# A change to a kernel

A Trainium2 kernel in raw Bass for eight cores. Each change is traced through the code before it is run; then its result is given, and at the end why.

## The inputs

From the reference program:

~~~python
D_MODEL = 1024
BATCH = 4
SEQ = 4096
DEPTH = 1
N_META = 16
MIX_WIDTH = D_MODEL
ATTN_WIDTH = MIX_WIDTH // 2
POOL_WIDTH = MIX_WIDTH - ATTN_WIDTH
ATTN_HEADS = 4
ATTN_VDIM = ATTN_WIDTH // ATTN_HEADS
ATTN_QKDIM = ATTN_VDIM // 2
POOL_WINDOWS = (2, 4, 8, 16)
POOL_GROUPS = len(POOL_WINDOWS)
POOL_GDIM = POOL_WIDTH // POOL_GROUPS
N_EXPERTS = 16
EC_CAPACITY_FACTOR = 2
D_FF_EXPERT = 2816
Q_BLOCK = 128
EPS = 1e-6
IN_WIDTH = 4 * ATTN_HEADS * ATTN_QKDIM + ATTN_WIDTH + POOL_WIDTH
def setup_inputs(seed: int = 0) -> dict:
    key = jax.random.key(seed)
    ks = jax.random.split(key, 16)
    f32 = jnp.float32
    nrm = lambda k, s, sc: jax.random.normal(k, s, f32) * sc
    return {
        "x": jax.random.normal(ks[0], (BATCH, SEQ, D_MODEL), f32),
        "meta_tokens": nrm(ks[1], (N_META, D_MODEL), 1.0),
        "g_mix": 1.0 + nrm(ks[2], (DEPTH, D_MODEL), 0.02),
        "w_in": nrm(ks[3], (DEPTH, D_MODEL, IN_WIDTH), D_MODEL ** -0.5),
        "lam_vecs": nrm(ks[4], (DEPTH, 4, ATTN_QKDIM), 0.1),
        "subln_gain": 1.0 + nrm(ks[5], (DEPTH, ATTN_VDIM), 0.02),
        "pool_w": nrm(ks[6], (DEPTH, POOL_GROUPS, POOL_GDIM, POOL_GDIM), POOL_GDIM ** -0.5),
        "pool_scale": 1.0 + nrm(ks[7], (DEPTH, POOL_WIDTH), 0.02),
        "w_o": nrm(ks[8], (DEPTH, MIX_WIDTH, D_MODEL), MIX_WIDTH ** -0.5),
        "g_ffn": 1.0 + nrm(ks[9], (DEPTH, D_MODEL), 0.02),
        "router_w": nrm(ks[10], (DEPTH, D_MODEL, N_EXPERTS), D_MODEL ** -0.5),
        "w_gate": nrm(ks[11], (DEPTH, N_EXPERTS, D_MODEL, D_FF_EXPERT), D_MODEL ** -0.5),
        "w_up": nrm(ks[12], (DEPTH, N_EXPERTS, D_MODEL, D_FF_EXPERT), D_MODEL ** -0.5),
        "w_down": nrm(ks[13], (DEPTH, N_EXPERTS, D_FF_EXPERT, D_MODEL), D_FF_EXPERT ** -0.5),
        "g_final": 1.0 + nrm(ks[14], (D_MODEL,), 0.02),
    }
~~~

## The kernel

This version passes the check below. Parts that the changes do not touch are left out, as marked.

~~~python
from contextlib import ExitStack
import math
import numpy as np
import ml_dtypes
import concourse.bass as bass
import concourse.mybir as mybir
from concourse.bass_utils import run_bass_kernel_spmd
F32 = mybir.dt.float32
BF16 = mybir.dt.bfloat16
I32 = mybir.dt.int32
ALU = mybir.AluOpType
AF = mybir.ActivationFunctionType
AX = mybir.AxisListType
D = 1024
L = 4112
NT = 33
LP = NT * 128
NE = 16
CAP = 514
FF = 2816
NF = FF // 128
NP = NF // 2
EPS = 1e-6
LAM_INIT = 0.2
SLOT_TILES = [(2, 128), (130, 128), (258, 128), (386, 128), (0, 2)]
NBLK = 33
RING, NSTG = 14, 6
TOTAL = NE * NBLK
STEPS = 88
HALF_BITS = 13
SEG = 4 * 128 + 16
WINDOWS = (2, 4, 8, 16)
CH = 384
NCH = LP // CH
QB = 3
NTO = 16
NXT = 4
HORD = (3, 0, 2, 1)
NPT, NTMP, AV_GAP = 7, 4, 2
CAST_LAG = 9
NACC = 3
class Eng:
    def __init__(self, nc, e):
        self.nc = nc
        self.e = e
        self.passed = {}
    def wait_ge(self, sem, v):
        if v > self.passed.get(sem.num, 0):
            self.passed[sem.num] = v
            self.e.wait_ge(sem, v)
class Sems:
    def __init__(self, nc):
        self.nc = nc
        self.by = {}
    def __getitem__(self, name):
        if name not in self.by:
            self.by[name] = self.nc.alloc_semaphore(name="s_" + name)
        return self.by[name]
def slope(h):
    return 2.0 ** (-2.0 * (h + 1))
# ... lines 61 to 75 left out
    before, inside, after = [], [], []
# ... lines 77 to 93 left out
def exp_order(items):
    todo, out = list(items), []
    while todo:
        k = 1 if len(todo) > 1 and todo[0][0] == "d" and todo[1][0] != "d" else 0
        out.append(todo.pop(k))
        if k:
            out.append(todo.pop(0))
    return out
TILE_STEPS = [("aT", 1, 300, 0), ("aE", 1, 0, 0.4), ("w0", 1, 1024, 0), ("w1", 1, 1024, 0), ("w2", 1, 1024, 0), ("w3", 1, 1024, 0),
# ... lines 103 to 106 left out
DRAIN_STEPS = ["aT", "aE", "w0", "w1", "w2", "w3", "h0", "w4", "w5", "t0", "w6", "t1", "w7", "e0", "h1", "l0", "sq", "l1", "t2", "t3", "e1", "n2"]
DRAIN_NEXT = [("aT", "l2"), ("aE", "l3"), ("w1", "mx"), ("w2", "ex"), ("w4", "sm")]
DRAIN = 100
UNIT_COST = (1.2, 1.2, 1.1, 1.05)
def drain_tiles(slots, a):
    order = []
    for i in range(QB):
        g = NT - QB + i
        for what in DRAIN_STEPS:
            order.append((g, what))
            if i:
                order += [(g - 1, y) for x, y in DRAIN_NEXT if x == what]
    order += [(NT - 1, y) for x, y in DRAIN_NEXT]
    for k, x in enumerate(order):
        slots[a + 13 + k]["tile"].append(x)
# ... lines 122 to 219 left out
    ex, i = divmod(b, NBLK)
# ... lines 221 to 249 left out
def build():
    nc = bass.Bass("TRN2", target_bir_lowering=False)
    S = Sems(nc)
    def din(name, shape, dt=F32):
        return nc.dram_tensor(name, list(shape), dt, kind="ExternalInput").ap()
# ... lines 255 to 278 left out
    validm_d = din("validm", [128, NT])
    vm1_d = din("validm1", [128, NT])
    corr_d = din("pool_corr", [128, 4, 16])
    same_d = din("same_expert", [128, 128])
    sel_d = din("sel", [128, NE])
    orow_d = din("out_rows", [128, NTO], I32)
    out = nc.dram_tensor("out", [128 * NTO, D], F32, kind="ExternalOutput").ap()
    hsum = nc.dram_tensor("hsum", [LP, D], F32, kind="Internal").ap()
    n2d = nc.dram_tensor("n2d", [LP, D], BF16, kind="Internal").ap()
    pTd = nc.dram_tensor("pTd", [512, LP], BF16, kind="Internal").ap()
    pTd_v = pTd.rearrange("(g p) t -> p g t", p=128)
    w_o_v = w_o.rearrange("(c p) n -> p c n", p=128)
    p_order, p_at = proj_units()
# ... lines 292 to 298 left out
    d_of = {i: p for p, i in d_at.items()}
# ... lines 300 to 302 left out
    with ExitStack() as g_:
        def sb(name, shape, dt=F32, es=g_):
            return es.enter_context(nc.sbuf_tensor("sb_" + name, list(shape), dt))
        def ps(name, shape, dt=F32, es=g_):
            return es.enter_context(nc.psum_tensor("ps_" + name, list(shape), dt))
# ... lines 308 to 321 left out
        epsc = sb("epsc", [128, 1])
# ... lines 323 to 327 left out
        P = ps("P", [128, 8, 512])
# ... lines 329 to 337 left out
        with s1:
            KT = sb("KT", [128, 4, LP], BF16, s1)
            QT = sb("QT", [128, 4, LP], BF16, s1)
            Vx = sb("Vx", [128, NT * 520], BF16, s1)
            V = Vx[:].rearrange("p (j h d) -> p j h d", j=NT, h=4)
# ... lines 343 to 345 left out
            with ExitStack() as sa:
# ... lines 347 to 351 left out
                UB = [sb(f"UB{i}", [128, 400], F32, sa) for i in range(6)]
# ... lines 353 to 362 left out
            with ExitStack() as sq_:
                PT = [sb(f"PT{i}", [128, 2, CH], BF16, sq_) for i in range(NPT)]
                tmp = [sb(f"tmp{i}", [128, 2, CH], F32, sq_) for i in range(NTMP)]
                acc = [sb(f"acc{i}", [128, 2, 387], F32, sq_) for i in range(NACC)]
                QZ = [sb(f"QZ{i}", [128, 4, 2, CH], BF16, sq_) for i in range(2)]
# ... lines 368 to 385 left out
        SC = [P[:, 0:2, :], P[:, 2:4, :]]
        OA = P[:, 4:6, :]
        M0, M1 = P[:, 6, :], P[:, 7, :]
        def logits(g):
            return (P[:, 0, :] if g >= NT - QB else M1)[:, 0:NE]
# ... lines 391 to 395 left out
        NCONST = 16 * len(const_loads)
# ... lines 397 to 408 left out
        B = [P[:, i, :] for i in range(8)]
# ... lines 410 to 415 left out
        OH = [sb(f"OH{i}", [128, 3, 128], BF16) for i in range(4)]
        idxv = sb("idxv", [128, 5, 5])
        idxf = sb("idxf", [128, 5])
        idxi = [sb(f"idxi{i}", [128, 5], I32) for i in range(3)]
        gat = [sb(f"gat{i}", [128, 5]) for i in range(3)]
        xg = sb("xg", [128, 5, D], BF16)
        xgT = [sb(f"xgT{i}", [128, 8, 516], BF16) for i in range(2)]
        hidT = sb("hidT", [128, NF, 516], BF16)
        stg = [sb(f"stg{i}", [128, 2048]) for i in range(NSTG)]
        Wr = [sb(f"Wr{i}", [128, 2048], BF16) for i in range(RING)]
        sg = [sb(f"sg{i}", [128, 257]) for i in range(2)]
        yt = [sb(f"yt{i}", [128, D]) for i in range(5)]
        yl = sb("yl", [128, 144])
        NFB = 2 * NSTG
        fb = [stg[i // 2][:, (i % 2) * D:(i % 2 + 1) * D] for i in range(NFB)]
        gfin = sb("gfin", [128, D])
        orow = sb("orow", [128, NTO], I32)
        sqf = Wr[0][:, 0:D]
        ssq3 = sb("ssq3", [128, NTO])
        rstd3 = sb("rstd3", [128, NTO])
        EV = {"act": "evA", "dve": "evD"}
        NEVA = max(n for (k, by, n) in p_at.values() if by == "act")
        NEVD = max(n for (k, by, n) in p_at.values() if by == "dve")
        PRJ = NCH * 15
        def xbank(ex, k):
            return B[(6 * ex + k) % 8]
        def cast_done(E, b):
            sem, n = cast_at[b]
            E.wait_ge(S[sem], n)
        def block_free(E, b):
            ex, i = divmod(b, NBLK)
            if i < 22:
                sem = "ud" if (i % 4 >= 2 if i < 20 else i == 21) else "gd"
                E.wait_ge(S[sem], 44 * ex + (8 * (i // 4) + 8 if i < 20 else 44))
            elif i < 32:
                E.wait_ge(S["wd"], 10 * ex + i - 21)
            else:
                E.wait_ge(S["dn"], 8 * (ex + 1))
        def cast_block(E, e, b, copy):
            E.wait_ge(S["d_w%d" % (b % NSTG)], 16 * (b // NSTG + 1))
            if b >= RING:
                block_free(E, b - RING)
            copy(Wr[b % RING][:], stg[b % NSTG][:]).then_inc(S[cast_at[b][0]], 1)
        def tokens_end(E):
            E.wait_ge(S["aff"], NT)
            E.wait_ge(S["lge"], NT)
            E.wait_ge(S["lgd"], NT)
            E.wait_ge(S["d_h1s"], 16 * NT)
            E.wait_ge(S["d_n2"], 16 * NT)
        def first_pass_end(E):
            E.wait_ge(S["prj"], PRJ)
            E.wait_ge(S["poolmm"], 4 * NCH)
            E.wait_ge(S["evA"], NEVA)
            E.wait_ge(S["evD"], NEVD)
            E.wait_ge(S["pooled"], 4 * NCH)
        def score_free(E, t):
            if t >= 2:
                p = order_s[t - 2]
                if p in d_at:
                    E.wait_ge(S["bi"], d_at[p] + 1)
                else:
                    E.wait_ge(S["ex"], e_at[p] + 1)
        def sync_program(e):
            E = Eng(nc, e)
            def load_x(g):
                if g >= NXT:
                    E.wait_ge(S["nt"], g - NXT + 1)
                e.dma_start(out=xt[g % NXT][:], in_=hx[g * 128:(g + 1) * 128, :]).then_inc(S["d_xt%d" % (g % NXT)], 16)
            def pool_rows_out(c):
                t0 = max(0, c * CH - 8)
                o0 = t0 - (c * CH - 8)
                n = CH + 8 if c == NCH - 1 else CH
                E.wait_ge(S["evA"], p_at[(c, "P", 3)][2])
                E.wait_ge(S["pz"], 9)
                e.dma_start(out=pTd_v[:, :, t0:t0 + n - o0], in_=pTc[c % 2][:, :, o0:n]).then_inc(S["d_ps%d" % (c % 2)], 16)
# ... lines 491 to 495 left out
            def load_w(i):
                if i >= 4:
                    E.wait_ge(S["wcA" if i % 2 else "wcD"], (i - 4) // 2 + 1)
                e.dma_start(out=stgA[i % 4], in_=w_in[i]).then_inc(S["d_ws%d" % (i % 4)], 16)
# ... lines 500 to 524 left out
            for sl in slots_:
                for g, what in sl["tile"]:
# ... lines 527 to 537 left out
                    elif what == "h1":
                        E.wait_ge(S["h1a"], 2 * g + 2)
                        e.dma_start(out=hsum[g * 128:(g + 1) * 128, :], in_=h1t).then_inc(S["d_h1s"], 16)
                    elif what == "n2":
                        E.wait_ge(S["n2b"], g + 1)
                        e.dma_start(out=n2d[g * 128:(g + 1) * 128, :], in_=n2b[:]).then_inc(S["d_n2"], 16)
            tokens_end(E)
            e.dma_start(out=gfin[:], in_=gfin_rep_d).then_inc(S["d_gf"], 16)
            e.dma_start(out=orow[:], in_=orow_d).then_inc(S["d_gf"], 16)
            for b in range(TOTAL):
                if b >= NSTG:
                    cast_done(E, b - NSTG)
                e.dma_start(out=stg[b % NSTG][:], in_=w_blk[b]).then_inc(S["d_w%d" % (b % NSTG)], 16)
            for j in range(NTO):
                E.wait_ge(S["of"], j + 1)
                e.dma_start(out=out[j * 128:(j + 1) * 128, :], in_=fb[j % NFB]).then_inc(S["d_of%d" % (j % NFB)], 16)
            for i in range(NFB):
                E.wait_ge(S["d_of%d" % i], 16 * ((NTO - 1 - i) // NFB + 1))
        def pool_program(e):
            E = Eng(nc, e)
            roots = [0]
            def root(to, frm, eps, done):
                n = frm.shape[1]
                e.tensor_scalar(out=to, in0=frm, scalar1=eps, scalar2=None, op0=ALU.add).then_inc(S["rt0"], 1)
                roots[0] += 1
                E.wait_ge(S["rt0"], roots[0])
                e.tensor_tensor(out=to, in0=to, in1=mhalf[:, 0:n], op=ALU.pow).then_inc(done, 1)
            def rows_scale(g):
                E.wait_ge(S["sqA"], g + 1)
                root(rstdA[:, g:g + 1], ssqA[:, g:g + 1], D * EPS, S["rsA"])
            e.memset(epsc[:], EPS).then_inc(S["pz"], 1)
            e.memset(mhalf[:], -0.5).then_inc(S["pz"], 1)
            for i in range(6):
# ... lines 571 to 584 left out
            def queries(c):
                if c >= 2:
                    E.wait_ge(S["sc"], chunk_end[c - 2])
                for m in range(2):
                    rows = slice(64 * m, 64 * m + 64)
                    e.tensor_copy(out=QZ[c % 2][rows, :, m, :], in_=QT[rows, :, c * CH:(c + 1) * CH]).then_inc(S["qz"], 1)
                    E.wait_ge(S["qz"], 2 * c + m + 1)
# ... lines 592 to 607 left out
            tokens_end(E)
            e.memset(xg[:], 0.0).then_inc(S["mz"], 1)
            e.memset(hidT[:], 0.0).then_inc(S["mz"], 1)
            e.memset(yl[:], 0.0).then_inc(S["mz"], 1)
            E.wait_ge(S["mz"], 3)
            def gather(ex):
                E.wait_ge(S["idx"], ex + 1)
                for st, (s0, ns) in enumerate(SLOT_TILES):
                    if ex:
                        E.wait_ge(S["tr3"], (ex - 1) * 5 + st + 1)
                    e.indirect_dma_start(
                        out=xg[0:ns, st, :], out_offset=None, in_=n2d,
                        in_offset=bass.IndirectOffsetOnAxis(ap=idxi[ex % 3][0:ns, st:st + 1], axis=0),
                    ).then_inc(S["d_g%d" % st], 16)
            def scatter(ex, st, ns):
                e.indirect_dma_start(
                    out=hsum,
                    out_offset=bass.IndirectOffsetOnAxis(ap=idxi[ex % 3][0:ns, st:st + 1], axis=0),
                    in_=yt[st][0:ns, :], in_offset=None, compute_op=ALU.add,
                ).then_inc(S["d_s%d" % st], 16)
            gather(0)
            for ex in range(NE):
                if ex + 1 < NE:
                    gather(ex + 1)
                for st in range(5):
                    E.wait_ge(S["d_s%d" % st], 16 * ex)
                for st, (s0, ns) in enumerate(SLOT_TILES[:4]):
                    E.wait_ge(S["yvA" if st % 2 else "yvD"], 4 * ex + 2 + st // 2 + 1)
                    scatter(ex, st, ns)
                E.wait_ge(S["yvL"], 2 * ex + 2)
                scatter(ex, 4, 2)
            for st in range(5):
                E.wait_ge(S["d_s%d" % st], 16 * NE)
            cast_done(E, TOTAL - 1)
            cast_done(E, TOTAL - 2)
            E.wait_ge(S["d_gf"], 32)
            for j in range(NTO):
                if j >= NFB:
                    E.wait_ge(S["d_of%d" % (j % NFB)], 16 * (j // NFB))
                e.indirect_dma_start(
                    out=fb[j % NFB], out_offset=None, in_=hsum,
                    in_offset=bass.IndirectOffsetOnAxis(ap=orow[:, j:j + 1], axis=0),
                ).then_inc(S["d_hf%d" % (j % NFB)], 16)
        def tensor_program(e):
            E = Eng(nc, e)
            E.wait_ge(S["d_early"], 32)
            def norm_transposes(g):
                bt = (M0, M1)[g % 2].bitcast(BF16).rearrange("p (c n) -> p c n", c=8)
                E.wait_ge(S["nt"], g + 1)
                if g >= 2:
                    E.wait_ge(S["nT"], g - 1)
                for cc in range(8):
                    i = e.transpose(out=bt[:, cc, :], in_=nt[g % 2][:, cc * 128:(cc + 1) * 128], identity=identb[:])
                i.then_inc(S["tr"], 1)
            def unit_bank(u):
                k = p_at[u][0]
                if k >= 6:
                    _, by, n = p_at[p_order[k - 6]]
                    E.wait_ge(S[EV[by]], n)
                return P[:, k % 6, :]
            def pool_products(c):
                for gi in range(4):
                    to = unit_bank((c, "P", gi))
                    E.wait_ge(S["pooled"], 4 * c + gi + 1)
                    e.matmul(to[:, 0:CH], lhsT=pw_b[:, gi, :], rhs=pooled[gi][:], start=True, stop=True).then_inc(S["poolmm"], 1)
# ... lines 673 to 798 left out
            def slots(ex, k, to):
                K = 11 * ex + k
                E.wait_ge(S["bld"], K + 1)
                for jj in range(3):
                    j = 3 * k + jj
                    i = e.matmul(to[:, 0:25], lhsT=OH[K % 4][:, jj, :], rhs=R5[ex % 2][:, j, :, :].rearrange("p a v -> p (a v)"),
                                 start=j == 0, stop=j == NT - 1)
                i.then_inc(S["cmm"], 1)
            def rows_transposed(ex, st, to):
                bt = to[:].bitcast(BF16).rearrange("p (c n) -> p c n", c=8)
                E.wait_ge(S["d_g%d" % st], 16 * (ex + 1))
                if st:
                    E.wait_ge(S["xgT"], 5 * ex + st)
                for cc in range(8):
                    i = e.transpose(out=bt[:, cc, :], in_=xg[:, st, cc * 128:(cc + 1) * 128], identity=identb[:, :])
                i.then_inc(S["tr3"], 1)
# ... lines 815 to 880 left out
            def last_slots(ex):
                E.wait_ge(S["lc"], ex + 1)
                for half in range(2):
                    E.wait_ge(S["yvA"], 4 * ex + 1 + 2 * half)
                    for c4 in range(4):
                        col = (4 * half + c4) * 2
                        i = e.transpose(out=xbank(ex + 1, 4 if half else 7)[:, c4 * 128:(c4 + 1) * 128], in_=yl[:, col:col + 128], identity=identf[:])
                    i.then_inc(S["lt"], 1)
# ... lines 889 to 918 left out
        def vector_program(e):
            E = Eng(nc, e)
            def norm(g):
                E.wait_ge(S["sqA"], g + 1)
                E.wait_ge(S["d_xt%d" % (g % NXT)], 16 * (g // NXT + 1))
                E.wait_ge(S["rsA"], g + 1)
                if g >= 2:
                    E.wait_ge(S["tr"], g - 1)
                e.scalar_tensor_tensor(out=nt[g % 2][:], in0=xt[g % NXT][:], scalar=rstdA[:, g:g + 1], in1=gmix[:], op0=ALU.mult, op1=ALU.mult).then_inc(S["nt"], 1)
# ... lines 928 to 968 left out
            def weight(i):
                E.wait_ge(S["d_ws%d" % (i % 4)], 16 * (i // 4 + 1))
                src = stgA[i % 4].rearrange("p (c n) -> p c n", c=8)
                if i in (0, 4):
                    src = stgA[i % 4].rearrange("p (c h d) -> p c h d", c=8, h=4)
                e.tensor_copy(out=wcasts[i], in_=src).then_inc(S["wcD"], 1)
# ... lines 975 to 982 left out
            def lambdas():
                E.wait_ge(S["d_const"], NCONST)
                lam4 = lam_rep.rearrange("p (i w k) -> p i w k", i=2, w=2)
                e.tensor_tensor(out=lamt[:], in0=lam4[:, :, 0, :], in1=lam4[:, :, 1, :], op=ALU.mult).then_inc(S["lam"], 1)
                E.wait_ge(S["lam"], 1)
                e.tensor_reduce(out=lam2[:], in_=lamt[:], axis=AX.X, op=ALU.add).then_inc(S["lam"], 1)
                e.tensor_copy(out=pw_b[:], in_=pw_f).then_inc(S["pwb"], 1)
            def gains():
                E.wait_ge(S["lamx"], 1)
                e.tensor_tensor(out=neglam[:], in0=lam2[:, 1:2], in1=lam2[:, 0:1], op=ALU.subtract).then_inc(S["lam"], 1)
                E.wait_ge(S["lam"], 3)
                e.tensor_scalar(out=neglam[:], in0=neglam[:], scalar1=-LAM_INIT, scalar2=None, op0=ALU.add).then_inc(S["lam"], 1)
                e.tensor_scalar(out=subln[:], in0=subln[:], scalar1=(1.0 - LAM_INIT) * math.sqrt(128.0), scalar2=None, op0=ALU.mult).then_inc(S["lam"], 1)
                for cc in range(8):
                    e.tensor_scalar(out=rw_g[:, cc, :], in0=rw_f[:, cc, :], scalar1=gffn_col[:, cc:cc + 1], scalar2=32.0, op0=ALU.mult, op1=ALU.mult).then_inc(S["rwg"], 1)
# ... lines 998 to 1032 left out
            def phase_end(k):
                ph = phases[k]
                u = sum(1 for x in unit_phase if x < k)
                A = acc[u % NACC]
# ... lines 1037 to 1207 left out
            def ranks(a, b, n):
                E.wait_ge(S["rt"], n)
                e.scalar_tensor_tensor(out=pos[:, a:b, :], in0=msk[:, a:b, :], scalar=-1001.0, in1=pos[:, a:b, :], op0=ALU.mult, op1=ALU.add).then_inc(S["rt"], 1)
                E.wait_ge(S["rt"], n + 1)
                e.tensor_tensor(out=pos[:, a:b, :], in0=pos[:, a:b, :], in1=basep[:, a:b].unsqueeze(2).to_broadcast([128, b - a, NT]), op=ALU.add).then_inc(S["rt"], 1)
# ... lines 1213 to 1227 left out
            def slot_places(ex):
                n = 2 + 13 * ex + 5
                pe = pos[:, ex, :]
                E.wait_ge(S["vp"], n)
                e.tensor_scalar(out=pb5[:], in0=pe, scalar1=128.0, scalar2=None, op0=ALU.is_ge).then_inc(S["vp"], 1)
                for i in range(2, 6):
                    E.wait_ge(S["vp"], n + i - 1)
                    e.scalar_tensor_tensor(out=pb5[:], in0=pe, scalar=128.0 * i, in1=pb5[:], op0=ALU.is_ge, op1=ALU.add).then_inc(S["vp"], 1)
                E.wait_ge(S["vp"], n + 5)
                if ex:
                    E.wait_ge(S["bld"], 11 * ex)
                e.scalar_tensor_tensor(out=pa[:], in0=pb5[:], scalar=-128.0, in1=pe, op0=ALU.mult, op1=ALU.add).then_inc(S["vp"], 1)
            def slot_values(ex):
                n = 2 + 13 * ex + 11
                E.wait_ge(S["vp"], n)
                e.tensor_tensor(out=eqb[:], in0=iota_s[:, 0:5].unsqueeze(1).to_broadcast([128, NT, 5]),
                                in1=pb5[:].unsqueeze(2).to_broadcast([128, NT, 5]), op=ALU.is_equal).then_inc(S["vp"], 1)
                E.wait_ge(S["vp"], n + 1)
                if ex >= 2:
                    E.wait_ge(S["cmm"], 11 * (ex - 1))
                e.tensor_tensor(out=R5[ex % 2][:], in0=eqb[:].unsqueeze(3).to_broadcast([128, NT, 5, 5]),
                                in1=vals[:].unsqueeze(2).to_broadcast([128, NT, 5, 5]), op=ALU.mult).then_inc(S["vp"], 1)
            def slot_rows(ex, k):
                K = 11 * ex + k
                E.wait_ge(S["vp"], 2 + 13 * ex + 13)
                if K >= 4:
                    E.wait_ge(S["cmm"], K - 3)
                e.tensor_tensor(out=OH[K % 4][:], in0=iota_s[:].unsqueeze(1).to_broadcast([128, 3, 128]),
                                in1=pa[:, 3 * k:3 * k + 3].unsqueeze(2).to_broadcast([128, 3, 128]), op=ALU.is_equal).then_inc(S["bld"], 1)
            def rows_and_gates(ex, frm):
                par = ex % 3
                E.wait_ge(S["cmm"], 11 * (ex + 1))
                if ex:
                    E.wait_ge(S["gt"], 3 * ex)
                e.tensor_copy(out=idxv[:], in_=frm[:, 0:25].rearrange("p (a v) -> p a v", a=5)).then_inc(S["idxv"], 1)
                E.wait_ge(S["idxv"], ex + 1)
                e.scalar_tensor_tensor(out=idxf[:], in0=idxv[:, :, 0], scalar=64.0, in1=idxv[:, :, 1], op0=ALU.mult, op1=ALU.add).then_inc(S["gt"], 1)
                E.wait_ge(S["gt"], 3 * ex + 1)
                if ex >= 3:
                    for st in range(5):
                        E.wait_ge(S["d_s%d" % st], 16 * (ex - 2))
                e.tensor_scalar(out=idxi[par][:], in0=idxf[:], scalar1=0.25, scalar2=None, op0=ALU.add).then_inc(S["idx"], 1)
                e.tensor_tensor(out=gat[par][:], in0=idxv[:, :, 2], in1=idxv[:, :, 3], op=ALU.add).then_inc(S["gt"], 1)
                E.wait_ge(S["gt"], 3 * ex + 2)
                e.tensor_tensor(out=gat[par][:], in0=gat[par][:], in1=idxv[:, :, 4], op=ALU.add).then_inc(S["gt"], 1)
            def rows_in(ex, st, frm):
                s0, ns = SLOT_TILES[st]
                bt = frm[:].bitcast(BF16).rearrange("p (c n) -> p c n", c=8)
                E.wait_ge(S["tr3"], ex * 5 + st + 1)
                if ex >= 2:
                    E.wait_ge(S["ud"], 44 * (ex - 1))
                e.tensor_tensor(out=xgT[ex % 2][:, :, s0:s0 + ns], in0=bt[:, :, 0:ns], in1=gffn_col[:, :].unsqueeze(2).to_broadcast([128, 8, ns]), op=ALU.mult).then_inc(S["xgT"], 1)
            def rows_out(ex, half):
                for st in (0, 2):
                    s0, ns = SLOT_TILES[st]
                    E.wait_ge(S["dn"], 8 * ex + 4 * half + st + 1)
                    if ex:
                        E.wait_ge(S["d_s%d" % st], 16 * ex)
                    e.tensor_scalar(out=yt[st][0:ns, 512 * half:512 * (half + 1)], in0=xbank(ex, 4 + 5 * half + st)[0:ns, 0:512], scalar1=gat[ex % 3][0:ns, st:st + 1], scalar2=None,
                                    op0=ALU.mult).then_inc(S["yvD"], 1)
            def last_slots_copied(ex):
                E.wait_ge(S["dl"], ex + 1)
                if ex:
                    E.wait_ge(S["lt"], 2 * ex)
                e.tensor_copy(out=yl[:, 0:16], in_=xbank(ex, 8)[:, 0:16]).then_inc(S["lc"], 1)
            def last_slots_out(ex):
                for half in range(2):
                    E.wait_ge(S["lt"], 2 * ex + half + 1)
                    if ex:
                        E.wait_ge(S["d_s4"], 16 * ex)
                    e.tensor_scalar(out=yt[4][0:2, 512 * half:512 * (half + 1)], in0=xbank(ex + 1, 4 if half else 7)[0:2, 0:512], scalar1=gat[ex % 3][0:2, 4:5], scalar2=None,
                                    op0=ALU.mult).then_inc(S["yvL"], 1)
            def weights(ex, step):
                b = cast_due.get(("castD", ex * STEPS + step))
                if b is not None:
                    cast_block(E, e, b, lambda o, i: e.tensor_copy(out=o, in_=i))
# ... lines 1304 to 1314 left out
            for ex in range(NE):
                nxt = ex + 1 < NE
                for pl in range(44):
                    p = 44 * ex + pl
                    f, half = divmod(pl, 2)
                    E.wait_ge(S["sil"], p + 1)
                    E.wait_ge(S["ud"], p + 1)
                    e.tensor_tensor(out=hidT[:, f, half * 257:half * 257 + 257], in0=sg[p % 2][:, :], in1=xbank(ex, 2 * (pl % 2) + 1)[:, 0:257], op=ALU.mult).then_inc(S["hid"], 1)
                    weights(ex, pl)
                    if ex and pl == 4:
                        last_slots_out(ex - 1)
                    if nxt:
# ... lines 1327 to 1330 left out
                        elif pl == 2:
                            slot_values(ex + 1)
                        if 3 <= pl < 14:
                            slot_rows(ex + 1, pl - 3)
                        elif pl == 18:
                            rows_and_gates(ex + 1, xbank(ex, 5))
                        elif pl in (31, 34, 37, 40, 43):
                            rows_in(ex + 1, (pl - 31) // 3, xbank(ex, 6))
                E.wait_ge(S["gt"], 3 * (ex + 1))
                for n in range(44):
                    weights(ex, 44 + n)
                    if n == 21:
                        rows_out(ex, 0)
                last_slots_copied(ex)
                rows_out(ex, 1)
            last_slots_out(NE - 1)
            E.wait_ge(S["d_gf"], 32)
            for j in range(NTO):
                E.wait_ge(S["rs3"], j + 1)
                E.wait_ge(S["d_hf%d" % (j % NFB)], 16 * (j // NFB + 1))
                e.scalar_tensor_tensor(out=fb[j % NFB], in0=fb[j % NFB], scalar=rstd3[:, j:j + 1], in1=gfin[:], op0=ALU.mult, op1=ALU.mult).then_inc(S["of"], 1)
        def scalar_program(e):
            E = Eng(nc, e)
            def square(g):
                E.wait_ge(S["d_xt%d" % (g % NXT)], 16 * (g // NXT + 1))
                if g >= 2:
                    E.wait_ge(S["tr"], g - 1)
                e.activation(out=nt[g % 2][:], in_=xt[g % NXT][:], func=AF.Square, accum_out=ssqA[:, g:g + 1]).then_inc(S["sqA"], 1)
            def norm_rows_in(g):
                c = g // QB
                E.wait_ge(S["tr"], g + 1)
                if c >= 2:
                    E.wait_ge(S["prj"], 15 * (c - 1))
                e.activation(out=nT[c % 2][:, :, (g % QB) * 128:(g % QB + 1) * 128], in_=(M0, M1)[g % 2].bitcast(BF16).rearrange("p (c n) -> p c n", c=8),
                             func=AF.Copy).then_inc(S["nT"], 1)
            def weight(i):
                E.wait_ge(S["d_ws%d" % (i % 4)], 16 * (i // 4 + 1))
                src = stgA[i % 4].rearrange("p (c n) -> p c n", c=8)
                dst = wvu[:, :, 768:1024] if i == 3 else wvu[:, :, 256:512]
                if i in (1, 5):
                    src = stgA[i % 4].rearrange("p (c h d) -> p c h d", c=8, h=4)
                    dst = wkq[:, :, i // 4, :, 1, :]
                e.activation(out=dst, in_=src, func=AF.Copy).then_inc(S["wcA"], 1)
            def pool_out(c):
                for gi in range(4):
                    k, by, n = p_at[(c, "P", gi)]
                    E.wait_ge(S["poolmm"], 4 * c + gi + 1)
                    if c >= 2:
                        E.wait_ge(S["d_ps%d" % (c % 2)], 16 * (c // 2))
                    e.activation(out=pTc[c % 2][:, gi, 0:CH], in_=P[:, k % 6, 0:CH], func=AF.Copy, scale=pscale_col[:, gi:gi + 1]).then_inc(S["evA"], 1)
            square(0)
            square(1)
# ... lines 1383 to 1388 left out
            for c in range(NCH):
# ... lines 1390 to 1392 left out
                for h in range(4):
                    k = p_at[(c, "K", h)][0]
                    E.wait_ge(S["prj"], 15 * c + h + 1)
                    e.activation(out=KT[:, h, c * CH:(c + 1) * CH], in_=P[:, k % 6, 0:CH], func=AF.Copy).then_inc(S["evA"], 1)
                if nxt:
                    norm_rows_in(3 * c + 3)
# ... lines 1399 to 1401 left out
                if c == 1:
                    E.wait_ge(S["lam"], 2)
                    e.activation(out=lam2[:], in_=lam2[:], func=AF.Exp).then_inc(S["lamx"], 1)
                    E.wait_ge(S["d_const"], NCONST)
                    e.activation(out=qexp[:], in_=qexp[:], func=AF.Exp).then_inc(S["qf"], 1)
                if c:
                    pool_out(c - 1)
# ... lines 1409 to 1413 left out
                for h in range(4):
                    k = p_at[(c, "Q", h)][0]
                    E.wait_ge(S["prj"], 15 * c + 8 + h + 1)
                    if c == 7 and h == 3:
                        E.wait_ge(S["pwb"], 1)
                        E.wait_ge(S["lam"], 1)
                    e.activation(out=QT[:, h, c * CH:(c + 1) * CH], in_=P[:, k % 6, 0:CH], func=AF.Copy, scale=0.125).then_inc(S["evA"], 1)
                if nxt:
                    norm_rows_in(3 * c + 5)
                for ti in range(QB):
                    k = p_at[(c, "V", ti)][0]
                    E.wait_ge(S["prj"], 15 * c + 12 + ti + 1)
                    if c == 0 and ti == 0:
                        E.wait_ge(S["wcA"], 4)
                        E.wait_ge(S["wcD"], 4)
                    e.activation(out=V[:, QB * c + ti, :, 0:128], in_=P[:, k % 6, :].rearrange("p (h d) -> p h d", h=4), func=AF.Copy).then_inc(S["evA"], 1)
            pool_out(NCH - 1)
            E.wait_ge(S["prj"], PRJ)
            E.wait_ge(S["d_const"], NCONST)
            wide = False
            for t, sl in enumerate(slots_):
                for a in sl["E"]:
# ... lines 1436 to 1442 left out
                    if p["kind"] == "d":
                        k = d_at[order_e[a]]
                        E.wait_ge(S["bi"], k + 1)
                        if p["h"]:
                            e.activation(out=PT[a % NPT][:, :, cols], in_=tmp[k % NTMP][:, :, cols], func=AF.Exp, bias=bias).then_inc(S["ex"], 1)
                        else:
                            e.activation(out=PT[a % NPT][:, :, cols], in_=tmp[k % NTMP][:, :, cols], func=AF.Exp).then_inc(S["ex"], 1)
                    else:
                        E.wait_ge(S["sc"], ts + 1)
                        e.activation(out=PT[a % NPT][:, :, cols], in_=SC[ts % 2][:, :, cols], func=AF.Exp, bias=bias).then_inc(S["ex"], 1)
                for g, what in sl["tile"]:
                    if what == "ex":
# ... lines 1455 to 1459 left out
                        if g:
                            E.wait_ge(S["aff"], g)
                        e.activation(out=lg[:], in_=logits(g), func=AF.Exp, scale=rstd2[:], bias=mx[:], accum_out=se[:]).then_inc(S["lge"], 1)
            tokens_end(E)
            def convert(b):
                cast_block(E, e, b, lambda o, i: e.activation(out=o, in_=i, func=AF.Copy))
            def rows_out(ex, half):
                E.wait_ge(S["gt"], 3 * (ex + 1))
                for st in (1, 3):
                    s0, ns = SLOT_TILES[st]
                    E.wait_ge(S["dn"], 8 * ex + 4 * half + st + 1)
                    if ex:
                        E.wait_ge(S["d_s%d" % st], 16 * ex)
                    e.activation(out=yt[st][:, 512 * half:512 * (half + 1)], in_=xbank(ex, 4 + 5 * half + st)[:, 0:512], func=AF.Copy, scale=gat[ex % 3][:, st:st + 1]).then_inc(S["yvA"], 1)
            def weights(ex, step):
                b = cast_due.get(("castA", ex * STEPS + step))
                if b is not None:
                    convert(b)
            for b in range(RING):
                convert(b)
            for ex in range(NE):
                for pl in range(44):
                    p = 44 * ex + pl
                    E.wait_ge(S["gd"], p + 1)
                    if p >= 2:
                        E.wait_ge(S["hid"], p - 1)
                    e.activation(out=sg[p % 2][:, :], in_=xbank(ex, 2 * (pl % 2))[:, 0:257], func=AF.Silu).then_inc(S["sil"], 1)
                    weights(ex, pl)
                for n in range(44):
                    weights(ex, 44 + n)
                    if n == 21:
                        rows_out(ex, 0)
                rows_out(ex, 1)
            for j in range(NTO):
                E.wait_ge(S["d_hf%d" % (j % NFB)], 16 * (j // NFB + 1))
                if j:
                    E.wait_ge(S["rm3"], j)
                e.activation(out=sqf, in_=fb[j % NFB], func=AF.Square, accum_out=ssq3[:, j:j + 1]).then_inc(S["rm3"], 1)
                E.wait_ge(S["rm3"], j + 1)
                e.activation(out=rstd3[:, j:j + 1], in_=ssq3[:, j:j + 1], func=AF.Ln, bias=epsc[:], scale=1.0 / D).then_inc(S["rl3"], 1)
                E.wait_ge(S["rl3"], j + 1)
                e.activation(out=rstd3[:, j:j + 1], in_=rstd3[:, j:j + 1], func=AF.Exp, scale=-0.5).then_inc(S["rs3"], 1)
        with nc.Block() as block:
            @block.tensor
            def _(e):
                tensor_program(e)
            @block.vector
            def _(e):
                vector_program(e)
            @block.scalar
            def _(e):
                scalar_program(e)
            @block.gpsimd
            def _(e):
                pool_program(e)
            @block.sync
            def _(e):
                sync_program(e)
# ... lines 1518 to 1561 left out
_NC_CACHE = {}
def _get_nc():
    if 0 not in _NC_CACHE:
        _NC_CACHE[0] = build()
    return _NC_CACHE[0]
# ... lines 1567 to 1584 left out
def _prep_inputs(x, meta_tokens, g_mix, w_in, lam_vecs, subln_gain, pool_w, pool_scale, w_o,
# ... lines 1586 to 1604 left out
    for core in range(8):
        b = core // 2
        hx = np.zeros((LP, D), np.float32)
        hx[:16] = meta
        hx[16:L] = x[b]
        m = dict(shared)
        m["out_rows"] = np.ascontiguousarray(16 + 128 * NTO * (core % 2) + 128 * np.arange(NTO, dtype=np.int32)[None, :]
                                             + np.arange(128, dtype=np.int32)[:, None])
        m["hx"] = hx
        in_maps.append(m)
    return in_maps
def kernel(x, meta_tokens, g_mix, w_in, lam_vecs, subln_gain, pool_w, pool_scale, w_o,
           g_ffn, router_w, w_gate, w_up, w_down, g_final):
    in_maps = _prep_inputs(x, meta_tokens, g_mix, w_in, lam_vecs, subln_gain, pool_w, pool_scale, w_o,
                           g_ffn, router_w, w_gate, w_up, w_down, g_final)
    nc = _get_nc()
    res = run_bass_kernel_spmd(nc, in_maps, core_ids=list(range(8)))
    outs = [np.concatenate([np.asarray(res.results[2 * b + i]["out"], dtype=np.float32) for i in range(2)]) for b in range(4)]
    return np.stack(outs, axis=0)
~~~

## The check

Each version is built for the chip and then run in the instruction-level simulator with its race detector on. The run must end, and the outputs must be finite and agree with the reference within bounds. A version can fail by a data race, a semaphore race, a deadlock, NaN or inf, wrong values, a read of memory that it has not written, or a refusal by the build. The simulator fills memory that was never written with NaN and refuses most reads of bytes that still belong to an earlier tile.

## Change 1, to the kernel above

~~~diff
--- before.py
+++ after.py
@@ -282,6 +282,7 @@
     same_d = din("same_expert", [128, 128])
     sel_d = din("sel", [128, NE])
     orow_d = din("out_rows", [128, NTO], I32)
+    obase_d = din("out_base", [128, 1])
     out = nc.dram_tensor("out", [128 * NTO, D], F32, kind="ExternalOutput").ap()
     hsum = nc.dram_tensor("hsum", [LP, D], F32, kind="Internal").ap()
     n2d = nc.dram_tensor("n2d", [LP, D], BF16, kind="Internal").ap()
@@ -426,11 +427,20 @@
         sg = [sb(f"sg{i}", [128, 257]) for i in range(2)]
         yt = [sb(f"yt{i}", [128, D]) for i in range(5)]
         yl = sb("yl", [128, 144])
-        NFB = 2 * NSTG
-        fb = [stg[i // 2][:, (i % 2) * D:(i % 2 + 1) * D] for i in range(NFB)]
+        free_rows = xg[:, 1:5, :].rearrange("p s n -> p (s n)").bitcast(F32)
+        free_cols = xgT[NE % 2][:].rearrange("p c n -> p (c n)")[:, 0:4096].bitcast(F32)
+        fb = [r[:, i * D:(i + 1) * D] for r in (free_rows, free_cols) for i in range(2)]
+        fb += [stg[i // 2][:, (i % 2) * D:(i % 2 + 1) * D] for i in range(2 * NSTG)]
         gfin = sb("gfin", [128, D])
         orow = sb("orow", [128, NTO], I32)
-        sqf = Wr[0][:, 0:D]
+        obase = sb("obase", [128, 1])
+        orel = sb("orel", [128, 5])
+        obelow = sb("obelow", [128, 5])
+        oidx = sb("oidx", [128, 5], I32)
+        sqf = xg[:, 0, :]
+        ssq4 = sb("ssq4", [128, 2, 5])
+        ssq5 = sb("ssq5", [128, 5])
+        rstd5 = sb("rstd5", [128, 5])
         ssq3 = sb("ssq3", [128, NTO])
         rstd3 = sb("rstd3", [128, NTO])
         EV = {"act": "evA", "dve": "evD"}
@@ -544,15 +554,15 @@
             tokens_end(E)
             e.dma_start(out=gfin[:], in_=gfin_rep_d).then_inc(S["d_gf"], 16)
             e.dma_start(out=orow[:], in_=orow_d).then_inc(S["d_gf"], 16)
+            e.dma_start(out=obase[:], in_=obase_d).then_inc(S["d_gf"], 16)
             for b in range(TOTAL):
                 if b >= NSTG:
                     cast_done(E, b - NSTG)
                 e.dma_start(out=stg[b % NSTG][:], in_=w_blk[b]).then_inc(S["d_w%d" % (b % NSTG)], 16)
             for j in range(NTO):
                 E.wait_ge(S["of"], j + 1)
-                e.dma_start(out=out[j * 128:(j + 1) * 128, :], in_=fb[j % NFB]).then_inc(S["d_of%d" % (j % NFB)], 16)
-            for i in range(NFB):
-                E.wait_ge(S["d_of%d" % i], 16 * ((NTO - 1 - i) // NFB + 1))
+                e.dma_start(out=out[j * 128:(j + 1) * 128, :], in_=fb[j]).then_inc(S["d_of"], 16)
+            E.wait_ge(S["d_of"], 16 * NTO)
         def pool_program(e):
             E = Eng(nc, e)
             roots = [0]
@@ -625,29 +635,47 @@
                     out_offset=bass.IndirectOffsetOnAxis(ap=idxi[ex % 3][0:ns, st:st + 1], axis=0),
                     in_=yt[st][0:ns, :], in_offset=None, compute_op=ALU.add,
                 ).then_inc(S["d_s%d" % st], 16)
+            def sums_in(ex):
+                for st, (s0, ns) in enumerate(SLOT_TILES):
+                    e.indirect_dma_start(
+                        out=yt[st][0:ns, :], out_offset=None, in_=hsum,
+                        in_offset=bass.IndirectOffsetOnAxis(ap=idxi[ex % 3][0:ns, st:st + 1], axis=0),
+                    ).then_inc(S["d_y%d" % st], 16)
             gather(0)
             for ex in range(NE):
                 if ex + 1 < NE:
                     gather(ex + 1)
                 for st in range(5):
                     E.wait_ge(S["d_s%d" % st], 16 * ex)
-                for st, (s0, ns) in enumerate(SLOT_TILES[:4]):
-                    E.wait_ge(S["yvA" if st % 2 else "yvD"], 4 * ex + 2 + st // 2 + 1)
-                    scatter(ex, st, ns)
-                E.wait_ge(S["yvL"], 2 * ex + 2)
-                scatter(ex, 4, 2)
-            for st in range(5):
-                E.wait_ge(S["d_s%d" % st], 16 * NE)
-            cast_done(E, TOTAL - 1)
-            cast_done(E, TOTAL - 2)
-            E.wait_ge(S["d_gf"], 32)
+                if ex < NE - 1:
+                    for st, (s0, ns) in enumerate(SLOT_TILES[:4]):
+                        E.wait_ge(S["yvA" if st % 2 else "yvD"], 4 * ex + 2 + st // 2 + 1)
+                        scatter(ex, st, ns)
+                    E.wait_ge(S["yvL"], 2 * ex + 2)
+                    scatter(ex, 4, 2)
+                else:
+                    sums_in(ex)
+            E.wait_ge(S["d_gf"], 48)
             for j in range(NTO):
-                if j >= NFB:
-                    E.wait_ge(S["d_of%d" % (j % NFB)], 16 * (j // NFB))
+                if j < 2:
+                    E.wait_ge(S["tr3"], 5 * NE)
+                elif j < 4:
+                    E.wait_ge(S["ud"], 44 * (NE - 1))
+                else:
+                    cast_done(E, TOTAL - NSTG + (j - 4) // 2)
                 e.indirect_dma_start(
-                    out=fb[j % NFB], out_offset=None, in_=hsum,
+                    out=fb[j], out_offset=None, in_=hsum,
                     in_offset=bass.IndirectOffsetOnAxis(ap=orow[:, j:j + 1], axis=0),
-                ).then_inc(S["d_hf%d" % (j % NFB)], 16)
+                ).then_inc(S["d_hf%d" % (j // 2)], 16)
+            E.wait_ge(S["oi"], 3)
+            E.wait_ge(S["d_of"], 16 * NTO)
+            for st, (s0, ns) in enumerate(SLOT_TILES):
+                E.wait_ge(S["oz"], st + 1)
+                e.indirect_dma_start(
+                    out=out, out_offset=bass.IndirectOffsetOnAxis(ap=oidx[0:ns, st:st + 1], axis=0),
+                    in_=yt[st][0:ns, :], in_offset=None, bounds_check=128 * NTO - 1, oob_is_err=False,
+                ).then_inc(S["d_oz"], 16)
+            E.wait_ge(S["d_oz"], 16 * 5)
         def tensor_program(e):
             E = Eng(nc, e)
             E.wait_ge(S["d_early"], 32)
@@ -1285,6 +1313,38 @@
                         E.wait_ge(S["d_s%d" % st], 16 * ex)
                     e.tensor_scalar(out=yt[st][0:ns, 512 * half:512 * (half + 1)], in0=xbank(ex, 4 + 5 * half + st)[0:ns, 0:512], scalar1=gat[ex % 3][0:ns, st:st + 1], scalar2=None,
                                     op0=ALU.mult).then_inc(S["yvD"], 1)
+            def rows_finished(ex, half):
+                for st in range(4):
+                    E.wait_ge(S["dn"], 8 * ex + 4 * half + st + 1)
+                    E.wait_ge(S["d_y%d" % st], 16)
+                    part = yt[st][:, 512 * half:512 * (half + 1)]
+                    e.scalar_tensor_tensor(out=part, in0=xbank(ex, (9 if half else 4) + st)[:, 0:512], scalar=gat[ex % 3][:, st:st + 1], in1=part,
+                                           op0=ALU.mult, op1=ALU.add).then_inc(S["yvA" if st % 2 else "yvD"], 1)
+            def last_slots_finished(ex):
+                E.wait_ge(S["d_y4"], 16)
+                for half in range(2):
+                    E.wait_ge(S["lt"], 2 * ex + half + 1)
+                    part = yt[4][0:2, 512 * half:512 * (half + 1)]
+                    e.scalar_tensor_tensor(out=part, in0=xbank(ex + 1, 4 if half else 7)[0:2, 0:512], scalar=gat[ex % 3][0:2, 4:5], in1=part,
+                                           op0=ALU.mult, op1=ALU.add).then_inc(S["yvL"], 1)
+            def result_rows(ex):
+                E.wait_ge(S["d_gf"], 48)
+                E.wait_ge(S["gt"], 3 * ex + 1)
+                e.tensor_scalar(out=orel[:], in0=idxf[:], scalar1=obase[:, 0:1], scalar2=None, op0=ALU.subtract).then_inc(S["oi"], 1)
+                E.wait_ge(S["oi"], 1)
+                e.tensor_scalar(out=obelow[:], in0=orel[:], scalar1=0.0, scalar2=8192.25, op0=ALU.is_lt, op1=ALU.mult).then_inc(S["oi"], 1)
+                E.wait_ge(S["oi"], 2)
+                e.scalar_tensor_tensor(out=oidx[:], in0=orel[:], scalar=0.25, in1=obelow[:], op0=ALU.add, op1=ALU.add).then_inc(S["oi"], 1)
+            def result(j):
+                E.wait_ge(S["rs3"], j // 4 + 1)
+                E.wait_ge(S["d_hf%d" % (j // 2)], 32)
+                e.scalar_tensor_tensor(out=fb[j], in0=fb[j], scalar=rstd3[:, j:j + 1], in1=gfin[:], op0=ALU.mult, op1=ALU.mult).then_inc(S["of"], 1)
+            def last_squares(a, b, ns, n):
+                E.wait_ge(S["rm4"], n)
+                e.tensor_tensor(out=ssq5[0:ns, a:b], in0=ssq4[0:ns, 0, a:b], in1=ssq4[0:ns, 1, a:b], op=ALU.add).then_inc(S["rq4"], 1)
+            def last_result(st, ns, n):
+                E.wait_ge(S["rs4"], n)
+                e.scalar_tensor_tensor(out=yt[st][0:ns, :], in0=yt[st][0:ns, :], scalar=rstd5[0:ns, st:st + 1], in1=gfin[0:ns, :], op0=ALU.mult, op1=ALU.mult).then_inc(S["oz"], 1)
             def last_slots_copied(ex):
                 E.wait_ge(S["dl"], ex + 1)
                 if ex:
@@ -1334,21 +1394,34 @@
                             slot_rows(ex + 1, pl - 3)
                         elif pl == 18:
                             rows_and_gates(ex + 1, xbank(ex, 5))
+                            if ex + 1 == NE - 1:
+                                result_rows(ex + 1)
                         elif pl in (31, 34, 37, 40, 43):
                             rows_in(ex + 1, (pl - 31) // 3, xbank(ex, 6))
                 E.wait_ge(S["gt"], 3 * (ex + 1))
-                for n in range(44):
-                    weights(ex, 44 + n)
-                    if n == 21:
-                        rows_out(ex, 0)
-                last_slots_copied(ex)
-                rows_out(ex, 1)
-            last_slots_out(NE - 1)
-            E.wait_ge(S["d_gf"], 32)
-            for j in range(NTO):
-                E.wait_ge(S["rs3"], j + 1)
-                E.wait_ge(S["d_hf%d" % (j % NFB)], 16 * (j // NFB + 1))
-                e.scalar_tensor_tensor(out=fb[j % NFB], in0=fb[j % NFB], scalar=rstd3[:, j:j + 1], in1=gfin[:], op0=ALU.mult, op1=ALU.mult).then_inc(S["of"], 1)
+                if nxt:
+                    for n in range(44):
+                        weights(ex, 44 + n)
+                        if n == 21:
+                            rows_out(ex, 0)
+                    last_slots_copied(ex)
+                    rows_out(ex, 1)
+                else:
+                    for n in range(44):
+                        weights(ex, 44 + n)
+                    for j in range(8):
+                        result(j)
+                    rows_finished(ex, 0)
+                    for j in range(8, NTO):
+                        result(j)
+                    last_slots_copied(ex)
+                    rows_finished(ex, 1)
+            last_slots_finished(NE - 1)
+            last_squares(0, 4, 128, 8)
+            for st in range(4):
+                last_result(st, 128, 1)
+            last_squares(4, 5, 2, 10)
+            last_result(4, 2, 2)
         def scalar_program(e):
             E = Eng(nc, e)
             def square(g):
@@ -1478,6 +1551,7 @@
             for b in range(RING):
                 convert(b)
             for ex in range(NE):
+                nxt = ex + 1 < NE
                 for pl in range(44):
                     p = 44 * ex + pl
                     E.wait_ge(S["gd"], p + 1)
@@ -1487,18 +1561,39 @@
                     weights(ex, pl)
                 for n in range(44):
                     weights(ex, 44 + n)
-                    if n == 21:
+                    if nxt and n == 21:
                         rows_out(ex, 0)
-                rows_out(ex, 1)
+                if nxt:
+                    rows_out(ex, 1)
+            E.wait_ge(S["tr3"], 5 * NE)
             for j in range(NTO):
-                E.wait_ge(S["d_hf%d" % (j % NFB)], 16 * (j // NFB + 1))
+                E.wait_ge(S["d_hf%d" % (j // 2)], 32)
                 if j:
                     E.wait_ge(S["rm3"], j)
-                e.activation(out=sqf, in_=fb[j % NFB], func=AF.Square, accum_out=ssq3[:, j:j + 1]).then_inc(S["rm3"], 1)
-                E.wait_ge(S["rm3"], j + 1)
-                e.activation(out=rstd3[:, j:j + 1], in_=ssq3[:, j:j + 1], func=AF.Ln, bias=epsc[:], scale=1.0 / D).then_inc(S["rl3"], 1)
-                E.wait_ge(S["rl3"], j + 1)
-                e.activation(out=rstd3[:, j:j + 1], in_=rstd3[:, j:j + 1], func=AF.Exp, scale=-0.5).then_inc(S["rs3"], 1)
+                e.activation(out=sqf, in_=fb[j], func=AF.Square, accum_out=ssq3[:, j:j + 1]).then_inc(S["rm3"], 1)
+                if j % 4 == 3:
+                    E.wait_ge(S["rm3"], j + 1)
+                    e.activation(out=rstd3[:, j - 3:j + 1], in_=ssq3[:, j - 3:j + 1], func=AF.Ln, bias=epsc[:], scale=1.0 / D).then_inc(S["rl3"], 1)
+                    E.wait_ge(S["rl3"], j // 4 + 1)
+                    e.activation(out=rstd3[:, j - 3:j + 1], in_=rstd3[:, j - 3:j + 1], func=AF.Exp, scale=-0.5).then_inc(S["rs3"], 1)
+            E.wait_ge(S["rm3"], NTO)
+            for half in range(2):
+                for st in range(4):
+                    E.wait_ge(S["yvA" if st % 2 else "yvD"], 4 * (NE - 1) + 2 * half + st // 2 + 1)
+                    if half or st:
+                        E.wait_ge(S["rm4"], 4 * half + st)
+                    e.activation(out=sqf[:, 0:512], in_=yt[st][:, 512 * half:512 * (half + 1)], func=AF.Square, accum_out=ssq4[:, half, st:st + 1]).then_inc(S["rm4"], 1)
+            def root(a, b, ns, n):
+                E.wait_ge(S["rq4"], n)
+                e.activation(out=rstd5[0:ns, a:b], in_=ssq5[0:ns, a:b], func=AF.Ln, bias=epsc[0:ns], scale=1.0 / D).then_inc(S["rl4"], 1)
+                E.wait_ge(S["rl4"], n)
+                e.activation(out=rstd5[0:ns, a:b], in_=rstd5[0:ns, a:b], func=AF.Exp, scale=-0.5).then_inc(S["rs4"], 1)
+            for half in range(2):
+                E.wait_ge(S["yvL"], 2 * (NE - 1) + half + 1)
+                E.wait_ge(S["rm4"], 8 + half)
+                e.activation(out=sqf[0:2, 0:512], in_=yt[4][0:2, 512 * half:512 * (half + 1)], func=AF.Square, accum_out=ssq4[0:2, half, 4:5]).then_inc(S["rm4"], 1)
+            root(0, 4, 128, 1)
+            root(4, 5, 2, 2)
         with nc.Block() as block:
             @block.tensor
             def _(e):
@@ -1610,6 +1705,7 @@
         m = dict(shared)
         m["out_rows"] = np.ascontiguousarray(16 + 128 * NTO * (core % 2) + 128 * np.arange(NTO, dtype=np.int32)[None, :]
                                              + np.arange(128, dtype=np.int32)[:, None])
+        m["out_base"] = np.full((128, 1), 16 + 128 * NTO * (core % 2), np.float32)
         m["hx"] = hx
         in_maps.append(m)
     return in_maps
~~~

### Trace

1. The diff in order.
- `out_base` input, [128,1] F32, with its map entry filled as 16 + 2048·(core % 2).
- `fb` becomes 16 buffers: two in `xg[:,1:5,:]`, two in `xgT[0]`, twelve in `stg`. `sqf` moves from `Wr[0]` to `xg[:,0,:]`. Small tiles are added.
- Sync: a third `d_gf` load; a single `d_of`.
- Pool: the last expert's scatter becomes `sums_in` (`d_y0..4`). Sixteen gathers use `d_hf0..7`, then five bounded scatters into `out` use `d_oz`.
- Vector: `rows_finished`, `last_slots_finished`, `result_rows`, `result`, `last_squares`, `last_result`.
- Scalar: no `rows_out` at expert 15; roots in groups of four; squares of `yt`.

2. Shapes of the aliases. `xg[:,1:5,:]` holds 4·1024 bf16 = 8192 B = 2048 fp32, which is two rows of D. `xgT[16 % 2]` is `xgT[0]`, 8·516 = 4128 bf16, of which 4096 give 2048 fp32. `stg` gives 6·2 halves. The total is 2+2+12 = 16 = NTO, so `fb[j]` never wraps. New space is about 4+60+80 = 144 B per partition before padding, and `gfin`, `orow` and `stg` existed already. Growth is small, so it likely fits; no sum is made.

3. May j = 0, 1 overwrite `xg`? The last readers are the transposes of expert 15, five per expert, counted in `tr3`. Pool waits `S["tr3"], 5 * NE` = 80, and Scalar waits the same before writing `sqf`. The gathers into `xg` precede those transposes through `d_g`. `sqf` is slot 0 and `fb[0:2]` are slots 1 to 4, so the bytes are disjoint.

4. May j = 2, 3 overwrite `xgT[0]`? Expert 14 is its last user, since expert 15 uses `xgT[1]`. The wait is `ud` ≥ 44·15 = 660, all up-products of expert 14. `rows_in` uses that same form of threshold, and the TensorE page of the Trainium skill says matmuls complete in program order, so earlier gate products are done too.

5. May j ≥ 4 overwrite `stg`? TOTAL = 528, and 522 % 6 = 0, so block 522+k sits in `stg[k]`. For j = 4, 5 the wait is block 522; for j = 14, 15 it is 527. Each is the last cast from that buffer, and the loading DMA precedes its cast. This closes the aliasing.

6. `sums_in(15)`. It follows `d_s` ≥ 16·15 = 240 on all five semaphores, so every add of experts 0 to 14 has landed in `hsum`, and the reads of `yt` by those scatters have ended. `idxi[0]` for expert 15 was waited through `idx` ≥ 16 in `gather(15)`, issued during trip 14. The later `fb` gathers only read `hsum`. No writer of `hsum` remains, so dropping `d_s` ≥ 256 loses nothing.

7. Does a result row come out stale? Rows of expert 15's tokens are first written from `fb` without its share. Pool then waits `d_of` ≥ 256, the full count of sixteen DMAs, before scattering the corrected rows. The five scatters carry distinct tokens, as 514 slots are distinct choices of one expert. The overwrite is thus ordered.

8. Index arithmetic. For core 0, base 16: token 0 gives −16, then −16 + 0.25 + 8192.25 = 8176.5, beyond 2047 under either rounding. For core 1, base 2064: the lowest is −2064, giving 6128.5, also out. Token 4111 on core 0 gives 4095.25, out. An in-range value r gives r + 0.25, the same form as `idxi`. `bounds_check=128 * NTO - 1` with `oob_is_err=False` drops the rest. `idxf` still holds expert 15, because no sixteenth `rows_and_gates` runs. `gt` ≥ 46 is its first increment for expert 15, and `d_gf` ≥ 48 covers all three loads.

9. `yvA` now rises from Vector for expert 15. Can it mix with Scalar's increments? Scalar ends at 60. Pool waits `yvA` ≥ 4·14+4 = 60 before `scatter(14, 3)`, later issues `sums_in`, and Vector waits `d_y0` before its first `yvD` or `yvA` step. The hand-over is ordered. Counts within the expert run st1 → 61, st3 → 62, st1 → 63, st3 → 64, matching `last_slots` waiting 61 and 63.

10. Banks at expert 15: 6·15 = 90, offset 2. Half 0 uses 6,7,0,1; half 1 uses 3,4,5,6; last slots use 2, then transposes into 7 and 4. `(9 if half else 4) + st` equals the former `4 + 5 * half + st`. Bank 7 is reused after 61 and bank 4 after 63, the reads of st1 in each half. The guards in `down` are left out; the counts they can wait on keep their meaning. Each finishing instruction has one PSUM and one SBUF tensor, which the PSUM page of the Trainium skill allows.

11. Do the results before `rows_finished(15, 0)` deadlock? Vector has finished its casts and waits `rs3` 2 and `d_hf0..3`. Pool needs blocks 522 and 523 cast. The last cast, 527, waits for block 513, expert 15's i = 18, a `ud` guard on gate/up, not on down. Scalar reaches its squares without waiting on down, since its `rows_out` is gone. Hence `rs3` 4 and `d_hf7` also arrive while PE may stand at a bank of half 1. No cycle forms.

12. Tail order. Scalar's eight squares follow `yvD`/`yvA` 61 to 64, then yt[4]'s two follow `yvL` 31 and 32, all produced before Vector's `last_squares(0, 4, 128, 8)`. Vector raises `rq4` 1; Scalar's root gives `rs4` 1; Vector scales four tiles; `rm4` 10 permits the last two rows; `rq4` 2 gives `rs4` 2. `oz` goes 1 to 5 in the order Pool waits. This closes without a cycle.

13. Same-engine dependences. `rm3`, `rm4`, `rl3` and `rl4` separate the writes of `sqf` and the Ln from its Exp. `oi` separates the three index steps. `last_result` reads Vector's own `yt` writes only after Scalar has squared them and returned `rs4`. `ssq4[0:2, half, 4]` is written before its `rm4` 10 read. Partial `yt[4]` rows stay 0:2 throughout, so no unwritten row is read.

14. Shared DMA counts. `d_hf` is waited only at 32 for two DMAs, and `d_of`, `d_oz` and `d_gf` only at totals, so no partial count can satisfy a wait that needs one particular DMA.

15. Weighing. No fault follows from the printed lines. The riskiest new access is the bounded scatter into `out` over rows already stored; `E.wait_ge(S["d_of"], 16 * NTO)` closes it, and distinct tokens keep its five parts apart. The remaining doubt is the left-out bank guards and the builder's treatment of the bitcast and bounded operands. The forecast is a pass.

Verdict before the run: it passes the check (chance of passing: 83 in 100).

### Result

The version passed the check. It also gave the right result on a Trainium2 chip.

## Why change 1 passed

A near version read memory that it had not written, or went out of bounds:

~~~text
RuntimeError: Attempt to read data for sbuf tensor sb_ssq4 (id: 172) accessed memory that's potentially conflicting with
  - sb_nt0 (line 306, 
~~~

From that version to this one:

~~~diff
--- before.py
+++ after.py
@@ -1340,7 +1340,7 @@
                 E.wait_ge(S["d_hf%d" % (j // 2)], 32)
                 e.scalar_tensor_tensor(out=fb[j], in0=fb[j], scalar=rstd3[:, j:j + 1], in1=gfin[:], op0=ALU.mult, op1=ALU.mult).then_inc(S["of"], 1)
-            def last_squares(a, b, n):
+            def last_squares(a, b, ns, n):
                 E.wait_ge(S["rm4"], n)
-                e.tensor_tensor(out=ssq5[:, a:b], in0=ssq4[:, 0, a:b], in1=ssq4[:, 1, a:b], op=ALU.add).then_inc(S["rq4"], 1)
+                e.tensor_tensor(out=ssq5[0:ns, a:b], in0=ssq4[0:ns, 0, a:b], in1=ssq4[0:ns, 1, a:b], op=ALU.add).then_inc(S["rq4"], 1)
             def last_result(st, ns, n):
                 E.wait_ge(S["rs4"], n)
@@ -1418,8 +1418,8 @@
                     rows_finished(ex, 1)
             last_slots_finished(NE - 1)
-            last_squares(0, 4, 8)
+            last_squares(0, 4, 128, 8)
             for st in range(4):
                 last_result(st, 128, 1)
-            last_squares(4, 5, 10)
+            last_squares(4, 5, 2, 10)
             last_result(4, 2, 2)
         def scalar_program(e):
~~~

The nearest break was the two-slot tile, st = 4. Scalar writes its sums of squares with `accum_out=ssq4[0:2, half, 4:5]`, so column 4 of `ssq4` holds data on partitions 0 and 1 only; columns 0 to 3 are written on all 128.

The new slice `ssq4[0:ns, 0, a:b]`, called as `last_squares(4, 5, 2, 10)`, reads just those two partitions, and `E.wait_ge(S["rm4"], n)` with n = 10 places it after all eight plus two squares. `root(4, 5, 2, 2)` and `last_result(4, 2, 2)` also stay within two rows.

The near version read `ssq4[:, 0, a:b]` and `ssq4[:, 1, a:b]`. Its call `last_squares(4, 5, 10)` therefore took partitions 2 to 127 of column 4, which nothing writes under that name. The message reports a read of `sb_ssq4` that conflicts with `sb_nt0`, an earlier tensor on the same bytes. The message does not name the instruction, but the call is this one: `last_squares(0, 4, 8)` finds every byte written and reads the same bytes in both versions, so the two versions differ in effect only in this call.

The deciding rule is the check's: it refuses most reads of bytes that still belong to an earlier tile, and this read is one of them. Those extra rows of `ssq5` would feed nothing, so likely only the checker objects; the near version on a chip is not run.

The trace in hindsight. Step 13 decided it: "Partial `yt[4]` rows stay 0:2 throughout, so no unwritten row is read", with column 4 written before `rm4` 10. It did not quote the `0:ns` slice in `last_squares`, and step 15 put the main risk in the scatter instead.

One slip, in step 8: "no sixteenth `rows_and_gates` runs". The calls cover experts 0 to 15, so the sixteenth is expert 15's own; no seventeenth runs. Its conclusion about `idxf` stands.

Step 10 rested on the left-out `down`, and step 11 on the left-out lines that fill `cast_at` and `cast_due`. The pass settles both, and the doubt about bitcast and bounded operands, in the simulator; the chip run gave the right result as well.

To carry over. When a change reduces a partial tile into a column of a shared statistics buffer, compare the partitions each writer fills, column by column, with the partitions every later read takes.
